# A change to a kernel

A Trainium2 kernel in raw Bass. Each change is traced through the code before it is run; then its result is given, and at the end why.

## The inputs

From the reference program:

~~~python
D_MODEL = 1024
BATCH = 1
SEQ = 512
DEPTH = 1
A_HEADS = 8
A_KV_HEADS = 2
A_HEAD_DIM = 64
WINDOW = 128
BLOCK = 128
N_BUCKETS = 32
MAX_DISTANCE = 128
B_HEADS = 4
B_KEY_DIM = 64
B_VAL_DIM = 128
B_RANK = 16
GATE_TAU = 16.0
CHUNK = 64
N_GROUPS = 4
EXPERTS_PER_GROUP = 8
TOP_K = 2
D_EXPERT = 256
EPS = 1e-6
NEG_INF = -1e30
IN_SPLITS = (
    A_HEADS * A_HEAD_DIM,
    A_KV_HEADS * A_HEAD_DIM,
    A_KV_HEADS * A_HEAD_DIM,
    B_HEADS * B_KEY_DIM,
    B_HEADS * B_KEY_DIM,
    B_HEADS * B_VAL_DIM,
    B_HEADS * B_VAL_DIM,
    B_RANK,
    D_MODEL,
    D_MODEL,
)
IN_WIDTH = sum(IN_SPLITS)
kernel_name = "hybrid_swa_gla_hier_moe_encoder"
_drawn_inputs = setup_inputs
def setup_inputs(seed: int = 0) -> dict:
    key = jax.random.key(seed)
    ks = jax.random.split(key, 22)
    f32 = jnp.float32
    def nrm(k, shape, scale):
        return jax.random.normal(k, shape, f32) * scale
    bk = B_HEADS * B_KEY_DIM
    return {
        "x": nrm(ks[0], (BATCH, SEQ, D_MODEL), 1.0),
        "w_in": nrm(ks[1], (DEPTH, D_MODEL, IN_WIDTH), D_MODEL ** -0.5),
        "rel_bias": nrm(ks[2], (N_BUCKETS, A_HEADS), 0.5),
        "attn_sink": nrm(ks[3], (DEPTH, A_HEADS), 0.5),
        "gla_wr_fwd": nrm(ks[4], (DEPTH, B_RANK, bk), B_RANK ** -0.5),
        "gla_br_fwd": nrm(ks[5], (DEPTH, bk), 0.1),
        "gla_wr_bwd": nrm(ks[6], (DEPTH, B_RANK, bk), B_RANK ** -0.5),
        "gla_br_bwd": nrm(ks[7], (DEPTH, bk), 0.1),
        "gla_norm": 1.0 + nrm(ks[8], (DEPTH, B_VAL_DIM), 0.01),
        "w_branch_a": nrm(ks[9], (DEPTH, A_HEADS * A_HEAD_DIM, D_MODEL), (A_HEADS * A_HEAD_DIM) ** -0.5),
        "w_branch_b": nrm(ks[10], (DEPTH, B_HEADS * B_VAL_DIM, D_MODEL), (B_HEADS * B_VAL_DIM) ** -0.5),
        "w_out": nrm(ks[11], (DEPTH, D_MODEL, D_MODEL), D_MODEL ** -0.5),
        "norm_mix": 1.0 + nrm(ks[12], (DEPTH, D_MODEL), 0.01),
        "norm_ffn": 1.0 + nrm(ks[13], (DEPTH, D_MODEL), 0.01),
        "router_group_w": nrm(ks[14], (DEPTH, D_MODEL, N_GROUPS), D_MODEL ** -0.5),
        "router_group_b": nrm(ks[15], (DEPTH, N_GROUPS), 0.01),
        "router_expert_w": nrm(ks[16], (DEPTH, D_MODEL, N_GROUPS * EXPERTS_PER_GROUP), D_MODEL ** -0.5),
        "router_expert_b": nrm(ks[17], (DEPTH, N_GROUPS * EXPERTS_PER_GROUP), 0.01),
        "expert_w_gate": nrm(ks[18], (DEPTH, N_GROUPS, EXPERTS_PER_GROUP, D_MODEL, D_EXPERT), D_MODEL ** -0.5),
        "expert_w_up": nrm(ks[19], (DEPTH, N_GROUPS, EXPERTS_PER_GROUP, D_MODEL, D_EXPERT), D_MODEL ** -0.5),
        "expert_w_down": nrm(ks[20], (DEPTH, N_GROUPS, EXPERTS_PER_GROUP, D_EXPERT, D_MODEL), D_EXPERT ** -0.5),
        "norm_final": 1.0 + nrm(ks[21], (D_MODEL,), 0.01),
    }
def setup_inputs(seed=0):
    import zlib
    import numpy as np
    out = dict(_drawn_inputs(seed))
    spreads = {}
    factors = {'attn_sink': 28.272,
     'gla_br_bwd': 2.861,
     'gla_norm': 17.917,
     'router_group_b': 44.267,
     'router_expert_b': 14.642,
     'norm_final': 30.056,
     'rel_bias': 2.855,
     'norm_ffn': 4.923}
    for name, (base, spread) in spreads.items():
        noise = np.random.default_rng([zlib.crc32(name.encode()), seed]).standard_normal(out[name].shape)
        drawn = base * np.exp(spread * noise) if base else spread * noise
        out[name] = __import__('jax').numpy.asarray(drawn.astype(out[name].dtype))
    for name, factor in factors.items():
        out[name] = (out[name] * factor).astype(out[name].dtype)
    return out
~~~

## The kernel

This version passes the check below. Parts that the changes do not touch are left out, as marked.

~~~python
import math
from contextlib import ExitStack
import numpy as np
import concourse.bass as bass
from concourse import mybir
F32 = mybir.dt.float32
F32R = mybir.dt.float32r
BF16 = mybir.dt.bfloat16
I32 = mybir.dt.int32
U32 = mybir.dt.uint32
ALU = mybir.AluOpType
ACT = mybir.ActivationFunctionType
AX = mybir.AxisListType.X
P = 128
SEQ = 512
D = 1024
NT = SEQ // P
KC = D // P
# ... lines 19 to 27 left out
EXPERTS = NG * NE
FE = 256
# ... lines 30 to 39 left out
GATE_A, GATE_B = TOK0 + TOKW, TOK0 + TOKW + D
SLOTS = 64
PAIRS = EXPERTS // 2
LAST = PAIRS - 2
# ... lines 44 to 47 left out
for _name, _w in (("ident", P), ("triF", P), ("triB", P), ("exF", P), ("exB", P),
                  ("incl", P), ("before", P), ("ones", P), ("iota", P), ("ind", 2), ("key4", NG), ("key8", NE),
                  ("e512", EXPERTS), ("tokval", 2 * NT), ("thr", (ROUNDS - 1) * PAIRS)):
# ... lines 51 to 53 left out
def constants():
    c = np.zeros((P, CONST_W), np.float32)
    s, t = np.arange(P)[:, None], np.arange(P)[None, :]
    put = {
# ... lines 58 to 71 left out
        "thr": np.broadcast_to(np.repeat(SLOTS * np.arange(1, ROUNDS), PAIRS), (P, (ROUNDS - 1) * PAIRS)),
# ... lines 73 to 89 left out
def hybrid_encoder(nc, x, w_in, rel_bias, attn_sink, wr_f, br_f, wr_b, br_b, gla_norm, w_a, w_b, w_out,
                   norm_mix, norm_ffn, rg_w, rg_b, re_w, re_b, e_gate, e_up, e_down, norm_final,
                   c_mat, c_onehot, c_mask, out):
    hn_dram = nc.dram_tensor("hn_rows", (SEQ, D), F32).ap()
    z_dram = nc.dram_tensor("expert_rows", (2 * SEQ, D), F32).ap()
    v_dram = nc.dram_tensor("bias_by_distance", (HEADS, 512), F32).ap()
    ctx = ExitStack()
    with ctx:
        def sb(name, shape, dt=F32):
            return ctx.enter_context(nc.sbuf_tensor(name, shape, dt))
        def sem(name):
            return ctx.enter_context(nc.semaphore(name))
        cst = sb("cst", [P, CONST_W])
        K = {n: cst[:, a:b] for n, (a, b) in CONST.items()}
        rw = sb("rw", [P, KC, NG + EXPERTS])
        rb = sb("rb", [P, NG + EXPERTS])
        sink = sb("sink", [P, HEADS])
        gn = sb("gn", [P, GV])
        gcol = sb("gcol", [P, KC])
# ... lines 109 to 115 stand in the diff
        half = sb("half", [P, GH])
        lg = sb("lg", [P, NT, NG + EXPERTS])
        rs = sb("rs", [P, 8, NT])
        selb = sb("selb", [P, NT, EXPERTS], BF16)
        beforeb, onesb = sb("beforeb", [P, P], BF16), sb("onesb", [P, P], BF16)
        place = sb("place", [P, 2 * NT])
        pi = sb("pi", [P, 5, 2 * NT], I32)
        pf = sb("pf", [P, 2, 2 * NT])
        wts = sb("wts", [P, 2, NT])
        ztab, gtab = sb("ztab", [P, P], I32), sb("gtab", [P, P], I32)
        zcol, gcolm = sb("zcol", [P, 3], I32), sb("gcolm", [P, 3], I32)
        cnt = sb("cnt", [1, EXPERTS + PAIRS])
        acti = sb("acti", [1, P], I32)
        actf = sb("actf", [1, P])
        def place_at(at, name, width, dt=F32):
            with ExitStack() as gap:
                if at:
                    gap.enter_context(nc.sbuf_tensor(f"below_{name}", [P, at], F32))
                return gap.enter_context(nc.sbuf_tensor(name, [P, width], dt))
        WSLOT = 2 * (3 * D * FE) // P
        PART = WSLOT // 6
        XH, XL = 0, KC * 512
        YA = XL + KC * 512
        TOK = YA + 2 * GRP * 512
# ... lines 140 to 142 left out
        xh, xl = (v3(place_at(a_, n_, KC * 512, F32R), 512) for a_, n_ in ((XH, "x_high"), (XL, "x_low")))
        yah, yal = (v3(place_at(YA + i_ * 2048, n_, 2048, F32R), 512) for i_, n_ in enumerate(("ya_high", "ya_low")))
        tok = v3(place_at(TOK, "tok", NT * TOKW), TOKW)
        x_in = v3(place_at(YA, "x_in", NT * D), D)
        junk, junk_d = (place_at(TOK + HEADS * BAND + i_ * D, f"squares{i_}", D) for i_ in range(2))
        at_ = REST
# ... lines 149 to 171 left out
        at_ = REST
# ... lines 173 to 189 left out
        MG = at_
        mg = v3(place_at(at_, "merged", KC * 512), 512)
        at_ += KC * 512
        YB = at_
        ybh, ybl = (v3(place_at(at_ + i_ * 2048, n_, 2048, F32R), 512) for i_, n_ in enumerate(("yb_high", "yb_low")))
        at_ += 4096
        RING2 = at_
        wh2, wl2 = (v3(place_at(at_ + i_ * 2048, n_, 2048, F32R), 1024) for i_, n_ in enumerate(("w2_high", "w2_low")))
        at_ += 4096
        raw2 = v3(place_at(at_, "w2", 2048), 1024)
        at_ += 2048
# ... lines 201 to 206 stand in the diff
        hn_st = v3(place_at(MG, "hn_st", NT * D), D)
        gffn = place_at(YA + 2 * WSLOT, "gffn", D)[:, :]
        x2 = v3(place_at(YB, "x2", NT * D), D)
        hnT = v3(place_at(0, "hnT", KC * 512), 512)
        hot = place_at(0, "hot", 2 * NT * 2 * P, F32R)[:, :].rearrange("p (k a n) -> p k a n", k=2 * NT, a=2)
        ra = place_at(2048, "ra", NT * EXPERTS)[:, :].rearrange("p (t e) -> p t e", t=NT)
        r4 = place_at(2048 + NT * EXPERTS, "r4", 6 * NT * NE)[:, :].rearrange("p (k t i) -> p k t i", k=6, t=NT)
        sel = place_at(3000, "sel", 2 * NT * EXPERTS)[:, :].rearrange("p (k t e) -> p k t e", k=2, t=NT)
        root = place_at(3840, "root", P, F32R)[:, :]
# ... lines 216 to 236 stand in the diff
        zdiag = place_at(spare + 2 * SEQ, "zdiag", 4 * P)[:, :].rearrange("p (t w n) -> p t w n", t=2, w=2)
        assert spare + 2 * SEQ + 4 * P <= YA + 2 * WSLOT
        win = place_at(3840 + P, "slot_weights_in", 4 * NT)[:, :].rearrange("p (k i) -> p k i", i=2)
        lastw = place_at(3840 + P + 4 * NT, "last_weights", 4 + 2 * NT)
        wslot, tokf, rel4 = lastw[:, 0:2], lastw[:, 2:4], v3(lastw[:, 4:4 + 2 * NT], NT)
        bank = [ctx.enter_context(nc.psum_tensor(f"bank{i}", [P, 512], F32)) for i in range(8)]
        names = """ident_in const_in norm_in onehot_in small_in rows_in0 rows_in1 rows_in2 rows_in3 v_out toep_in res_in gain_in
            raw1_in0 raw1_in1 hi_done lo_done w_used mh_done ml_done
            v_done vrow_done gc_done gcol_done
            mean_done ssA_done ssD_done rstd_done xn_done xT_done xh_done xl_done q_hi q_lo k_hi k_lo tokp_done tok_out
            lg_done mx_done nmx_done exp_done norm_done pt_done ptT_out pv_done ya_hi ya_out
            rt_done rT_out z_done abs_done ln_done la_done dk_done dec_done cum_done ecum_done kd_done kend_done
# ... lines 249 to 260 stand in the diff
        TOK_ORDER = [0, 3, 1, 2]
        HALVES = 14
        jobs = [("q", 0), ("q", 1), ("k", 0)] + [("tok", g) for g in TOK_ORDER]
        assert HALVES == 2 * len(jobs)
# ... lines 265 to 287 left out
        for u, what in enumerate(units):
            total[u % 2] += 32 if what[:2] == ("branch", 0) else 16
            landed.append(total[u % 2])
        raw1_value, total1 = [], [0] * RAWS
        for k in range(2 * len(jobs)):
            total1[k % RAWS] += 32 if jobs[k // 2][0] == "q" else 16
            raw1_value.append(total1[k % RAWS])
        def unit_used(eng, u):
            kind, side, j = units[u]
            if kind == "gate":
                eng.wait_ge(s["gate_done"], KC * side + j + 1)
            elif kind == "branch":
# ... lines 300 to 308 stand in the diff
        d_rows = e_down.rearrange("e (p j) n -> p e (j n)", p=P)
        block = ctx.enter_context(nc.Block())
        def key_blocks(b):
            return list(range(max(0, b - 1), min(NT, b + 2)))
# ... lines 313 to 328 left out
        def _(sp):
# ... lines 330 to 364 left out
            def load_unit(u):
# ... lines 366 to 375 left out
                    d4 = dst.rearrange("p (c n) -> p c n", c=4)
                    for kv in range(2):
                        rows = w_a[kv * GRP * DH:(kv + 1) * GRP * DH, 256 * j:256 * (j + 1)]
                        sp.dma_start(d4[kv * DH:(kv + 1) * DH, :, :], rows.rearrange("(g d) n -> d g n", d=DH)).then_inc(to, 16)
# ... lines 380 to 395 stand in the diff
            sp.wait_ge(s["yt_done"], NT)
            sp.wait_ge(s["yt_in"], NT)
            sp.wait_ge(s["o_sq"], NT)
            sp.wait_ge(s["br_done"], KC)
            sp.dma_start(gffn, norm_ffn.partition_broadcast(P)).then_inc(s["gain_in"], 16)
            for u in range(FREE, len(units)):
# ... lines 402 to 412 stand in the diff
            store_rows(0)
# ... lines 414 to 432 stand in the diff
                    with sp.Fori(0, PAIRS) as j:
# ... lines 434 to 440 stand in the diff
                rows = z_dram[2 * P * t:2 * P * (t + 1), :].rearrange("(p w) n -> p w n", w=2)
                if t < NT - 1:
                    sp.dma_start(zt[:, t], rows).then_inc(s[f"rows_in{t}"], 16)
                    if t == 1:
# ... lines 445 to 448 left out
            for t in range(NT):
                sp.wait_ge(s["f_last"], t + 1)
                sp.dma_start(out[t * P:(t + 1) * P, :], x2[:, t, :]).then_inc(s["out_done"], 16)
            sp.wait_ge(s["out_done"], 16 * NT)
        @block.gpsimd
        def _(pool):
# ... lines 455 to 461 left out
            for t in range(NT):
                pool.wait_ge(s["ssD_done" if t % 2 else "ssA_done"], t // 2 + 1)
                inverse_root(rstd[:, t:t + 1], ss[:, t:t + 1], D).then_inc(s["rstd_done"], 1)
# ... lines 465 to 467 left out
            pool.dma_start(bias, bass.AP(v_dram.tensor, 0, [[1, P], [512, HEADS], [1, BAND]])
# ... lines 469 to 491 left out
                pool.wait_ge(s["o_sq"], b + 1)
                inverse_root(ors[:, b, :], oss[:, b, :], GV).then_inc(s["rstd_done"], 1)
            for t in range(NT):
                pool.wait_ge(s["ssA_done"], NT // 2 + t + 1)
# ... lines 496 to 508 stand in the diff
                pool.indirect_dma_start(out=xg[k], out_offset=None, in_=hn_dram,
                                        in_offset=bass.IndirectOffsetOnAxis(ap=gcolm[:, k:k + 1], axis=0),
                                        bounds_check=SEQ - 1, oob_is_err=False).then_inc(s[f"gathered{k}"], 16)
            def scatter(t, n, k):
                pool.wait_ge(s["y_outA"], n + 2)
                nc.gpsimd.tensor_copy(zcol[:, k:k + 1], ztab[:, bass.ds(t, 1)]).then_inc(s["zcol_done"], 1)
                pool.wait_ge(s["y_outD"], n + 2)
                pool.sem_inc(s["pool_step"], 1)
                pool.wait_ge(s["zcol_done"], n + 3)
                pool.sem_inc(s["pool_step"], 1)
                pool.indirect_dma_start(out=z_dram, out_offset=bass.IndirectOffsetOnAxis(ap=zcol[:, k:k + 1], axis=0),
# ... lines 520 to 543 stand in the diff
                pool.reg_mov(done, 0)
                with pool.Fori(0, ROUNDS - 1) as r:
                    with pool.Fori(0, PAIRS) as j:
                        act_ = pool.value_load(acti[0:1, bass.ds(PAIRS * r + j, 1)], min_val=0, max_val=1)
                        with pool.If(act_ > 0):
                            dv = pool.snap(done, min_val=0, max_val=P)
# ... lines 550 to 558 stand in the diff
            for t in range(NT):
                pool.wait_ge(s["ssA_done"], NT // 2 + NT + t + 1)
                inverse_root(rstd3[:, t:t + 1], ss3[:, t:t + 1], D).then_inc(s["rstd_done"], 1)
        @block.tensor
        def _(pe):
# ... lines 564 to 568 left out
            def product(out_, stat, mov, first, last):
                for q_, (a_, b_) in enumerate(THREE):
                    ins_ = mm(out_, stat[a_], mov[b_], start=first and q_ == 0, stop=last and q_ == 2)
# ... lines 572 to 817 left out
            def turn_hn(t):
                pe.wait_ge(s["hn_done"], t + 1)
                for c in range(KC):
                    ins = tr(bank[2 * t + c // 4][:, (c % 4) * P:(c % 4 + 1) * P], hn_st[:, t, c * P:(c + 1) * P])
                    if c % 4 == 3:
                        ins.then_inc(s["hT_done"], 1)
# ... lines 824 to 856 left out
            def turn_x(n, k, loads):
                pe.wait_ge(s[f"gathered{k}"], 16 * loads)
                xv = xg[k].rearrange("p (q c) -> p c q", c=KC)
                for c in range(KC):
# ... lines 861 to 869 stand in the diff
                    if m == 0 and c == KC // 2:
                        pe.wait_ge(s["xgt_outD"], n + 1)
                    for e in range(2):
                        ins = mm(bank[2][e * SLOTS:(e + 1) * SLOTS, m * FE:(m + 1) * FE], xgT[:, c, e * SLOTS:(e + 1) * SLOTS],
                                 gu[m][e][:, c], start=(c == 0), stop=(c == KC - 1), skip_group_check=True)
                ins.then_inc(s[("g_done", "u2_done")[m]], 1)
            def turn_h(n):
                pe.wait_ge(s["h_done"], n + 1)
                hv = h_sb.rearrange("p (q j) -> p j q", j=2)
# ... lines 879 to 888 stand in the diff
                    for j in range(2):
                        for e in range(2):
                            ins = mm(bank[4 + f][e * SLOTS:(e + 1) * SLOTS, :], hT[:, j, e * SLOTS:(e + 1) * SLOTS],
                                     dn[e][:, j, f * 512:(f + 1) * 512], start=(j == 0), stop=(j == 1), skip_group_check=True)
# ... lines 893 to 914 stand in the diff
                done = pe.alloc_register("pe_pairs_done")
                pe.reg_mov(done, 0)
                with pe.Fori(0, ROUNDS - 1) as r:
                    with pe.Fori(0, PAIRS) as j:
                        act_ = pe.value_load(acti[0:1, bass.ds(PAIRS * r + j, 1)], min_val=0, max_val=1)
# ... lines 920 to 944 stand in the diff
                                 gu[m][e][:, c], start=(c == 0), stop=(c == KC - 1), skip_group_check=True)
# ... lines 946 to 960 stand in the diff
                            ins = mm(bank[4 + f][e * SLOTS:(e + 1) * SLOTS, :], hT[:, j, e * SLOTS:(e + 1) * SLOTS],
                                     dn[e][:, j, f * 512:(f + 1) * 512], start=(j == 0), stop=(j == 1), skip_group_check=True)
                    ins.then_inc(s["ldn_done"], 1)
            def to_tokens(i, f, tt, more):
# ... lines 965 to 1002 left out
        def _(act):
            A = nc.scalar.activation
# ... lines 1005 to 1019 left out
            def split_high(k):
# ... lines 1021 to 1026 left out
                for raw, h, _ in half_pieces(k):
# ... lines 1028 to 1064 left out
            def exps(i):
# ... lines 1066 to 1073 left out
                A(esk[:, i % 2:i % 2 + 1], sink[:, h:h + 1], ACT.Exp, bias=nmx[:, i % 2:i % 2 + 1])
                A(p_sb[:, i % 2, 0:n], s_sb[:, i % 2, 0:n], ACT.Exp, bias=nmx[:, i % 2:i % 2 + 1],
                  accum_out=den[:, i % 2:i % 2 + 1]).then_inc(s["exp_done"], 1)
# ... lines 1077 to 1092 left out
            def gate_sigmoid(side, j):
                m = KC * side + j
                act.wait_ge(s["gate_done"], m + 1)
                if side == 1 and j >= 2:
                    act.wait_ge(s["merged"], j - 1)
# ... lines 1098 to 1121 left out
            def absolute(b):
                act.wait_ge(s["la_done"], b + 1)
                A(lnbuf[:, b, :], bank[ZB[b]][:, :], ACT.Abs).then_inc(s["abs_done"], 1)
                if b == NT - 1:
                    act.wait_ge(s["abs_done"], NT)
                    n_ = step(A(lnbuf, lnbuf, ACT.Exp, scale=-1.0))
                    act.wait_ge(s["act_step"], n_)
# ... lines 1129 to 1162 left out
            def merged_high(j):
                if j == 0:
                    act.wait_ge(s["gate_done"], 2 * KC)
                act.wait_ge(s["merged"], j + 1)
# ... lines 1167 to 1196 left out
            for i in range(NT + 2):
# ... lines 1198 to 1200 left out
                if i >= 2:
                    t = i - 2
                    act.wait_ge(s["hT_done"], 2 * t + 1)
# ... lines 1204 to 1209 left out
            def x_evac(n):
                act.wait_ge(s["xt_done"], 2 * n + 1)
                A(xgT[:, 0:4, :], bank[0][:, :].rearrange("p (c n) -> p c n", c=4), ACT.Copy).then_inc(s["xgt_outA"], 1)
            def silu(n):
                act.wait_ge(s["u2_done"], n + 1)
                A(h_silu, bank[2][:, 0:FE], ACT.Silu).then_inc(s["silu2_done"], 1)
            def y_evac(n, k, waits):
                act.wait_ge(s["dn_done"], 2 * n + 1)
                if waits is not None:
                    act.wait_ge(s[f"scattered{k}"], 16 * waits)
                A(y_sb[k][:, 0:512], bank[4][:, :], ACT.Copy).then_inc(s["y_outA"], 1)
            def act_body(n, k, waits, following=True):
                silu(n)
                if following:
                    x_evac(n + 1)
                y_evac(n, k, waits)
# ... lines 1226 to 1238 stand in the diff
                done = act.alloc_register("act_pairs_done")
                act.reg_mov(done, 0)
                with act.Fori(0, ROUNDS - 1) as r:
                    with act.Fori(0, PAIRS) as j:
                        act_ = act.value_load(acti[0:1, bass.ds(PAIRS * r + j, 1)], min_val=0, max_val=1)
                        with act.If(act_ > 0):
                            dv = act.snap(done, min_val=0, max_val=P)
# ... lines 1246 to 1252 stand in the diff
                A(xgT[:, 0:4, :], bank[0][:, :].rearrange("p (c n) -> p c n", c=4), ACT.Copy).then_inc(s["lx_out"], 1)
            def last_silu(i):
                act.wait_ge(s["lu_last"], i + 1)
                A(h_silu, bank[2][:, 0:FE], ACT.Silu).then_inc(s["lsilu_done"], 1)
            def last_high(i):
# ... lines 1258 to 1274 left out
        def _(dve):
# ... lines 1276 to 1340 left out
            V.tensor_copy(beforeb[:], K["before"]).then_inc(s["cb_done"], 1)
            V.tensor_copy(onesb[:], K["ones"]).then_inc(s["cb_done"], 1)
            def maxima(i):
# ... lines 1344 to 1354 left out
                V.tensor_tensor_reduce(s_sb[:, i % 2, 0:n], bank[i % 2][:, 0:n], bias[:, h, band], 1.0,
                                       sink[:, h:h + 1], ALU.add, ALU.max, mx[:, i % 2:i % 2 + 1]).then_inc(s["mx_done"], 1)
                dve.wait_ge(s["mx_done"], i + 1)
                V.tensor_scalar(nmx[:, i % 2:i % 2 + 1], mx[:, i % 2:i % 2 + 1], -1.0, None, ALU.mult).then_inc(s["nmx_done"], 1)
            def normalise(i):
# ... lines 1360 to 1362 left out
                link(V.tensor_tensor(den[:, j:j + 1], den[:, j:j + 1], esk[:, j:j + 1], ALU.add))
                link(V.reciprocal(den[:, j:j + 1], den[:, j:j + 1]))
                V.tensor_scalar(p_sb[:, j, 0:n], p_sb[:, j, 0:n], den[:, j:j + 1], None, ALU.mult).then_inc(s["norm_done"], 1)
# ... lines 1366 to 1460 left out
            def merge(side, jj):
# ... lines 1462 to 1467 left out
                if side == 1:
                    for j in (2 * jj, 2 * jj + 1):
                        dve.wait_ge(s["mul_done"], KC + j + 1)
                        V.tensor_tensor(mg[:, j, :], mg[:, j, :], sigB[j % 2][:, :], ALU.add).then_inc(s["merged"], 1)
# ... lines 1472 to 1522 left out
            def router_in(t):
                dve.wait_ge(s["hT_done"], 2 * t + 2)
# ... lines 1525 to 1580 left out
            V.tensor_scalar(pi[:, 3, :], pi[:, 0, :], 2, (ROUNDS - 1) * PAIRS, ALU.logical_shift_right, ALU.bitwise_and)
# ... lines 1582 to 1596 left out
            for k in range(2 * NT):
                V.tensor_scalar(win[:, k, :], K["iota"][:, LAST:PAIRS], pf[:, 1, k:k + 1],
# ... lines 1599 to 1603 left out
            nr = (ROUNDS - 1) * PAIRS
            link(V.tensor_tensor(actf[:, 0:nr].rearrange("p (r j) -> p r j", j=PAIRS),
                                 cnt[:, EXPERTS:].unsqueeze(1).to_broadcast([1, ROUNDS - 1, PAIRS]),
                                 K["thr"][0:1, :].rearrange("p (r j) -> p r j", j=PAIRS), ALU.is_gt))
            link(V.tensor_reduce(actf[:, nr:nr + 1], actf[:, 0:nr], AX, ALU.max))
            V.tensor_copy(acti[:, 0:nr + 1], actf[:, 0:nr + 1]).then_inc(s["act_done"], 1)
            def x_evac(n):
                dve.wait_ge(s["xt_done"], 2 * n + 2)
                V.tensor_copy(xgT[:, 4:8, :], bank[1][:, :].rearrange("p (c n) -> p c n", c=4)).then_inc(s["xgt_outD"], 1)
            def hidden(n):
                dve.wait_ge(s["silu2_done"], n + 1)
                V.tensor_tensor(h_sb, h_silu, bank[2][:, FE:2 * FE], ALU.mult).then_inc(s["h_done"], 1)
            def h_evac(n):
                dve.wait_ge(s["ht_done"], n + 1)
                V.tensor_copy(hT, bank[3][:, 0:2 * P].rearrange("p (j n) -> p j n", j=2)).then_inc(s["hTs_done"], 1)
            def y_evac(n, k, waits):
                dve.wait_ge(s["dn_done"], 2 * n + 2)
                if waits is not None:
                    dve.wait_ge(s[f"scattered{k}"], 16 * waits)
                V.tensor_copy(y_sb[k][:, 512:1024], bank[5][:, :]).then_inc(s["y_outD"], 1)
            def dve_body(n, k, waits, following=True):
                hidden(n)
                if following:
                    x_evac(n + 1)
                h_evac(n)
                y_evac(n, k, waits)
            dve.wait_ge(s["ws_done"], 1)
# ... lines 1631 to 1643 stand in the diff
                dve.reg_mov(done, 0)
                with dve.Fori(0, ROUNDS - 1) as r:
                    with dve.Fori(0, PAIRS) as j:
                        act_ = dve.value_load(acti[0:1, bass.ds(PAIRS * r + j, 1)], min_val=0, max_val=1)
                        with dve.If(act_ > 0):
                            dv = dve.snap(done, min_val=0, max_val=P)
                            n = LAST + dv
# ... lines 1651 to 1657 stand in the diff
                V.tensor_copy(xgT[:, 4:8, :], bank[1][:, :].rearrange("p (c n) -> p c n", c=4)).then_inc(s["lx_out"], 1)
            def last_owner(i):
                for tt in range(NT):
                    V.tensor_scalar(owner[:, i, tt * P:(tt + 1) * P], K["iota"], rel4[:, i, tt:tt + 1], None, ALU.is_equal
# ... lines 1662 to 1678 left out
            link(V.tensor_copy(tokf, gtab[:, LAST:PAIRS]))
# ... lines 1680 to 1698 left out
            def final_add(t, w):
# ... lines 1700 to 1702 left out
                else:
                    dve.wait_ge(s["f_add"], 2 * t + 1)
                V.scalar_tensor_tensor(out=x2[:, t, :], in0=zt[:, t, w, :], scalar=wts[:, w, t:t + 1], in1=x2[:, t, :],
                                       op0=ALU.mult, op1=ALU.add).then_inc(s["f_add"], 1)
            def final_acc(t):
                if t < 2:
                    dve.wait_ge(s["f_add"], 2 * t + 2)
                for f in range(2):
                    accumulate(1, t, f, 2 * NT + (2 * f + t if t < 2 else 2 * t + f) + 1)
            def final_norm(t):
                dve.wait_ge(s["rstd_done"], 3 * NT + t + 1)
                V.scalar_tensor_tensor(out=x2[:, t, :], in0=x2[:, t, :], scalar=rstd3[:, t:t + 1], in1=gfin,
                                       op0=ALU.mult, op1=ALU.mult).then_inc(s["f_last"], 1)
# ... lines 1716 to 1736 left out
        return a.reshape((EXPERTS,) + a.shape[3:])
    if name in ("rel_bias", "norm_final"):
        return a
    return a.reshape(a.shape[1:])
# ... lines 1741 to 1747 stand in the diff
    args = [nc.dram_tensor(n, a.shape, mybir.dt.from_np(a.dtype), kind="ExternalInput").ap() for n, a in arrays.items()]
    out = nc.dram_tensor("out", (SEQ, D), F32, kind="ExternalOutput").ap()
    hybrid_encoder(nc, *args, out)
    r = run(nc, [arrays], core_ids=[0])
    return r.results[0]["out"].reshape(1, SEQ, D)
~~~

## The check

Each version is built for the chip and then run in the instruction-level simulator with its race detector on. The run must end, and the outputs must be finite and agree with the reference within bounds. A version can fail by a data race, a semaphore race, a deadlock, NaN or inf, wrong values, a read of memory that it has not written, or a refusal by the build. The simulator fills memory that was never written with NaN and refuses most reads of bytes that still belong to an earlier tile.

## Change 1, to the kernel above

~~~diff
--- before.py
+++ after.py
@@ -109,7 +109,8 @@
         ss, rstd = sb("ss", [P, NT]), sb("rstd", [P, NT])
         ss2, rstd2 = sb("ss2", [P, NT]), sb("rstd2", [P, NT])
         ss3, rstd3 = sb("ss3", [P, NT]), sb("rstd3", [P, NT])
-        mx, nmx, den, esk = (sb(n, [P, 2]) for n in ("mx", "nmx", "den", "esk"))
+        softmax = sb("softmax", [P, 4, 2])
+        mx, nmx, den, esk = (softmax[:, i_, :] for i_ in range(4))
         dec = sb("dec", [P, GH, 2 * NT])
         between = sb("between", [P, GH, NT - 1])
         oss, ors = sb("oss", [P, NT, GH]), sb("ors", [P, NT, GH])
@@ -201,6 +202,7 @@
         at_ = max(at_, END1)
         wr = place_at(at_, "wr", 512)[0:RANK + 1, :]
         sigB = [sigB0, place_at(at_, "sig1", 512)]
+        END_ALL = at_ + 512
         rT = e12_f[:, 3 * 512:4 * 512]
         lnbuf = kend
         mgh, mgl = (v3(place_at(a_, n_, KC * 512, F32R), 512) for a_, n_ in ((XH, "merged_high"), (XL, "merged_low")))
@@ -216,21 +218,25 @@
         ROOT = math.isqrt(NOWHERE // P)
         assert ROOT * ROOT * P == NOWHERE
         slot01 = place_at(YA, "slots01", 2 * WSLOT)
-        slot2a, slot2b = place_at(XL, "slot2a", 2 * PART), place_at(RING2, "slot2b", 3 * PART)
-        slot2c = place_at(YA + 2 * WSLOT, "slot2c", PART)
+        slot2a, slot2b = place_at(XL, "slot2a", 2 * PART), place_at(RING2, "slot2b", 5 * PART)
+        slot2c, slot2d = place_at(YA + 2 * WSLOT, "slot2c", PART), place_at(MG + 2 * D, "slot2d", PART)
         assert YA + 2 * WSLOT + PART <= MG
-        parts = [[slot01[:, k_ * WSLOT + i_ * PART:k_ * WSLOT + (i_ + 1) * PART] for i_ in range(6)] for k_ in range(2)]
-        parts.append([slot2a[:, 0:PART], slot2a[:, PART:2 * PART]]
-                     + [slot2b[:, i_ * PART:(i_ + 1) * PART] for i_ in range(3)] + [slot2c[:, :]])
-        xg = [place_at(MG + i_ * D, f"xg{i_}", D)[:, :] for i_ in range(3)]
+        assert RING2 + 4 * PART >= END_ALL
+        part0, part1 = ([slot01[:, (k_ + i_) * PART:(k_ + i_ + 1) * PART] for i_ in range(6)] for k_ in (0, 6))
+        behind = [slot2b[:, i_ * PART:(i_ + 1) * PART] for i_ in range(5)]
+        ring = (part0 + [behind[4], behind[3]] + behind[0:3] + [slot2c[:, :]] + part1
+                + [slot2a[:, i_ * PART:(i_ + 1) * PART] for i_ in range(2)] + [slot2d[:, :]])
+        R = len(ring)
+        EXTRA = 2 * 6
+        assert (6 * LAST) % R == 0 and R == EXTRA + 9
+        xg = [place_at(a_, n_, D)[:, :] for a_, n_ in ((MG, "xg0"), (MG + D, "xg1"), (XL, "xg_extra"))]
         xgT = v3(place_at(D, "xgT", D), P)
-        y_sb = [place_at(a_, n_, D)[:, :] for a_, n_ in ((0, "y0"), (2 * D, "y1"), (MG + 3 * D, "y2"))]
+        y_sb = [place_at(a_, n_, D)[:, :] for a_, n_ in ((0, "y0"), (2 * D, "y1"))]
         h_silu, h_sb = place_at(3 * D, "h_silu", FE)[:, :], place_at(3 * D + FE, "h_sb", FE)[:, :]
         hT = v3(place_at(3 * D + 2 * FE, "hT", 2 * P), P)
         zt = place_at(YA + WSLOT, "zt", NT * 2 * D)[:, :].rearrange("p (t w n) -> p t w n", t=NT, w=2)
         gfin = place_at(YA + WSLOT + NT * 2 * D, "gfin", D)[:, :]
         junk3 = place_at(YA + WSLOT + NT * 2 * D + D, "squares3", D)
-        assert [(LAST + i_) % 3 for i_ in range(2)] == [2, 0] and (LAST - 1) % 3 == 1
         ylast = [[place_at(XL + (2 * i_ + j_) * D, f"ylast{i_}{j_}", D, F32R)[:, :] for j_ in range(2)] for i_ in range(2)]
         spare = YA + WSLOT + NT * 2 * D + 2 * D
         owner = v3(place_at(spare, "owner", 2 * SEQ, F32R), SEQ)
@@ -249,12 +255,12 @@
             gt_done gt_out kt_out sc_done sc_out s_zero u_done u_out st_done o_done o_sq silu_done yt_in yt_done yb_hi yb_out
             gate_done br_done sig_done mul_done merged out_used wo_done x2_done hn_done hn_out
             hT_done hnT_outA hnT_outD rl_done rl_out rexp_in rexp_done selb_done cb_done rank_done hot_done root_done tab_done cnt_done tabs_done act_done
-            xg_zero zcol_done gathered0 gathered1 gathered2 xt_done xgt_outA xgt_outD gate_in0 gate_in1 gate_in2 up_in0 up_in1 up_in2 down_in0 down_in1 down_in2 g_done u2_done silu2_done h_done ht_done hTs_done dn_done
-            y_outA y_outD scattered0 scattered1 scattered2 gcolm_done moe_done f_add f_last out_done
+            xg_zero zcol_done gathered0 gathered1 gathered2 xt_done xgt_outA xgt_outD gate_in0 gate_in1 gate_in2 gate_in3 up_in0 up_in1 up_in2 up_in3 down_in0 down_in1 down_in2 down_in3 g_done u2_done silu2_done h_done ht_done hTs_done dn_done
+            y_outA y_outD scattered0 scattered1 gcolm_done moe_done f_add f_last out_done
             lx_done lx_out lu_last lsilu_done lh_done lht_done lhT_done ldn_done ltab_done ws_done ws_out
             ly_hi ly_lo comb_done f_acc dve_step act_step pool_step""".split()
         s = {n: sem(n) for n in names}
-        m_in = [[s[f"{m}{k}"] for m in ("gate_in", "up_in", "down_in")] for k in range(3)]
+        m_in = [[s[f"{m}{k}"] for m in ("gate_in", "up_in", "down_in")] for k in range(4)]
         raw1_in = [s[f"raw1_in{i}"] for i in range(RAWS)]
         raw2_in = raw1_in[0:2]
         w_rows = w_in.rearrange("(c p) n -> p c n", p=P)
@@ -300,9 +306,10 @@
                 eng.wait_ge(s["br_done"], KC * side + 2 * j + 2)
             else:
                 eng.wait_ge(s["out_used"], j + 1)
-        def slot_views(k):
-            gu = [[parts[k][2 * m + e].rearrange("p (c n) -> p c n", c=KC) for e in range(2)] for m in range(2)]
-            dn = [parts[k][4 + e].rearrange("p (j n) -> p j n", j=2) for e in range(2)]
+        def slot_views(first):
+            own = [ring[(first + i) % R] for i in range(6)]
+            gu = [[own[2 * m + e].rearrange("p (c n) -> p c n", c=KC) for e in range(2)] for m in range(2)]
+            dn = [own[4 + e].rearrange("p (j n) -> p j n", j=2) for e in range(2)]
             return gu, dn
         g_rows = e_gate.rearrange("e (p c) n -> p e (c n)", p=P)
         u_rows = e_up.rearrange("e (p c) n -> p e (c n)", p=P)
@@ -380,16 +387,17 @@
                 else:
                     sp.dma_start(dst.rearrange("p (c n) -> p c n", c=4),
                                  w_b.rearrange("(k p) n -> p k n", p=P)[:, :, 256 * j:256 * (j + 1)]).then_inc(to, 16)
-            def load_part(slot, pair, i):
-                m, e = i // 2, i % 2
-                sp.dma_start(parts[slot][i], (g_rows, u_rows, d_rows)[m][:, bass.ds(2 * pair + e, 1), :].rearrange(
-                    "p e n -> p (e n)")).then_inc(m_in[slot][m], 16)
-            def load_pair(slot, pair, waits):
+            def load_part(q):
+                pair, m, e = q // 6, q % 6 // 2, q % 2
+                sp.dma_start(ring[q % R], (g_rows, u_rows, d_rows)[m][:, 2 * pair + e, :]).then_inc(m_in[pair % 4][m], 16)
+            def load_extra(pair, waits):
                 for m in range(3):
                     waits(m)
                     for e in range(2):
-                        load_part(slot, pair, 2 * m + e)
+                        sp.dma_start(ring[EXTRA + 2 * m + e], (g_rows, u_rows, d_rows)[m][:, bass.ds(2 * pair + e, 1), :].rearrange(
+                            "p e n -> p (e n)")).then_inc(m_in[1][m], 16)
             sp.wait_ge(s["lo_done"], 2 * len(jobs))
+            load_part(6)
             FREE = 18
             for u in range(FREE):
                 load_unit(u)
@@ -402,11 +410,13 @@
                 load_unit(u)
                 k = u - FREE
                 if k < 12:
-                    load_part(k // 6, k // 6, k % 6)
+                    load_part(k if k < 6 else 6 + k)
                 if k == 8:
                     sp.wait_ge(s["br_done"], 2 * KC)
                 if 8 <= k < 8 + NT:
                     sp.dma_start(x2[:, k - 8, :], x[(k - 8) * P:(k - 7) * P, :]).then_inc(s["res_in"], 16)
+            sp.wait_ge(s["merged"], KC)
+            load_part(7)
             def store_rows(t):
                 sp.wait_ge(s["hn_done"], t + 1)
                 sp.dma_start(hn_dram[t * P:(t + 1) * P, :], hn_st[:, t, :]).then_inc(s["hn_out"], 16)
@@ -414,19 +424,22 @@
             store_rows(1)
             sp.wait_ge(s["wo_done"], 2 * NT)
             for t in range(2, NT):
-                load_part(2, 2, t - 2)
+                load_part(8 + t - 2)
                 store_rows(t)
-            for i in range(2, 6):
-                load_part(2, 2, i)
+            for q in (10, 11, 18, 19):
+                load_part(q)
+            sp.wait_ge(s["hn_out"], 16 * NT)
+            sp.wait_ge(s["hT_done"], 2 * NT)
+            load_part(20)
             def used(m, n):
                 sp.wait_ge(s[("g_done", "u2_done", "dn_done")[m]], (n + 1) * (2 if m == 2 else 1))
-            with sp.Fori(1, 5) as i:
-                for k in range(3):
-                    load_pair(k, 3 * i + k, lambda m: used(m, 3 * i + k - 3))
-            load_pair(0, PAIRS - 1, lambda m: used(m, PAIRS - 4))
+            for q in range(R, 6 * PAIRS):
+                used((q - R) % 6 // 2, (q - R) // 6)
+                load_part(q)
             sp.wait_ge(s["act_done"], 1)
             again = sp.value_load(acti[0:1, (ROUNDS - 1) * PAIRS:(ROUNDS - 1) * PAIRS + 1], min_val=0, max_val=1)
             with sp.If(again > 0):
+                used(2, LAST - 1)
                 done = sp.alloc_register("sp_pairs_done")
                 sp.reg_mov(done, 0)
                 with sp.Fori(0, ROUNDS - 1) as r:
@@ -434,7 +447,7 @@
                         act_ = sp.value_load(acti[0:1, bass.ds(PAIRS * r + j, 1)], min_val=0, max_val=1)
                         with sp.If(act_ > 0):
                             n = LAST + sp.snap(done, min_val=0, max_val=P)
-                            load_pair(1, j, lambda m: used(m, n - 1))
+                            load_extra(j, lambda m: used(m, n - 1))
                             sp.reg_add(done, done, 1)
             sp.wait_ge(s["moe_done"], 1)
             for t in range(NT):
@@ -496,13 +509,13 @@
                 inverse_root(rstd2[:, t:t + 1], ss2[:, t:t + 1], D).then_inc(s["rstd_done"], 1)
             pool.wait_ge(s["hn_out"], 16 * NT)
             pool.wait_ge(s["hT_done"], 2 * NT)
-            for k in range(3):
+            for k in range(2):
                 nc.gpsimd.memset(xg[k], 0.0).then_inc(s["xg_zero"], 1)
-            pool.wait_ge(s["xg_zero"], 3)
+            pool.wait_ge(s["xg_zero"], 2)
             pool.wait_ge(s["tabs_done"], 1)
             def gather(t, n, k, prev):
                 if prev:
-                    pool.wait_ge(s["xt_done"], 2 * n - 4)
+                    pool.wait_ge(s["xt_done"], 2 * n - 2)
                 nc.gpsimd.tensor_copy(gcolm[:, k:k + 1], gtab[:, bass.ds(t, 1)]).then_inc(s["gcolm_done"], 1)
                 pool.wait_ge(s["gcolm_done"], n + 1)
                 pool.sem_inc(s["pool_step"], 1)
@@ -520,24 +533,21 @@
                                         in_=y_sb[k], in_offset=None,
                                         bounds_check=2 * SEQ - 1, oob_is_err=False).then_inc(s[f"scattered{k}"], 16)
             gather(0, 0, 0, False)
-            gather(1, 1, 1, False)
             for i in range(PAIRS - LAST):
                 nc.gpsimd.tensor_copy(zcol[:, i:i + 1], ztab[:, LAST + i:LAST + i + 1]).then_inc(s["zcol_done"], 1)
                 pool.wait_ge(s["zcol_done"], i + 1)
                 pool.indirect_dma_start(out=z_dram, out_offset=bass.IndirectOffsetOnAxis(ap=zcol[:, i:i + 1], axis=0),
-                                        in_=xg[2], in_offset=None,
+                                        in_=xg[1], in_offset=None,
                                         bounds_check=2 * SEQ - 1, oob_is_err=False).then_inc(s["v_out"], 16)
             pool.wait_ge(s["v_out"], 48)
-            gather(2, 2, 2, False)
-            with pool.Fori(0, PAIRS // 3 - 1) as i:
-                for k in range(3):
-                    gather(3 * i + 3 + k, 3 * i + 3 + k, k, True)
-                    scatter(3 * i + k, 3 * i + k, k)
-            gather(PAIRS - 1, PAIRS - 1, 0, True)
-            for n in range(12, LAST):
-                scatter(n, n, n % 3)
-            for k in range(3):
-                pool.wait_ge(s[f"scattered{k}"], 16 * len(range(k, LAST, 3)))
+            gather(1, 1, 1, False)
+            gather(2, 2, 0, True)
+            for n in range(LAST):
+                if n + 3 < PAIRS:
+                    gather(n + 3, n + 3, (n + 3) % 2, True)
+                scatter(n, n, n % 2)
+            for k in range(2):
+                pool.wait_ge(s[f"scattered{k}"], 16 * (LAST // 2))
             again = pool.value_load(acti[0:1, (ROUNDS - 1) * PAIRS:(ROUNDS - 1) * PAIRS + 1], min_val=0, max_val=1)
             with pool.If(again > 0):
                 done = pool.alloc_register("pool_pairs_done")
@@ -550,9 +560,9 @@
                             n = LAST + dv
                             pool.wait_ge(s["xt_done"], 2 * n)
                             pool.sem_inc(s["pool_step"], 1)
-                            gather(PAIRS + PAIRS * r + j, n + 2, 1, False)
+                            gather(PAIRS + PAIRS * r + j, n + 2, 2, False)
                             scatter(PAIRS + PAIRS * r + j, n, 1)
-                            pool.wait_ge(s["scattered1"], 16 * dv + 16 * 6)
+                            pool.wait_ge(s["scattered1"], 16 * dv + 16 * (LAST // 2 + 1))
                             pool.sem_inc(s["pool_step"], 1)
                             pool.reg_add(done, done, 1)
             pool.sem_inc(s["moe_done"], 1)
@@ -861,9 +871,9 @@
                     ins = tr(bank[c // 4][:, (c % 4) * P:(c % 4 + 1) * P], xv[:, c, :])
                     if c % 4 == 3:
                         ins.then_inc(s["xt_done"], 1)
-            def gate_or_up(n, m, slot, loads):
-                gu, _ = slot_views(slot)
-                pe.wait_ge(m_in[slot][m], 32 * loads)
+            def gate_or_up(n, m, first, k, loads):
+                gu, _ = slot_views(first)
+                pe.wait_ge(m_in[k][m], 32 * loads)
                 for c in range(KC):
                     if m == 0 and c == 0:
                         pe.wait_ge(s["xgt_outA"], n + 1)
@@ -879,10 +889,10 @@
                 for j in range(2):
                     ins = tr(bank[3][:, j * P:(j + 1) * P], hv[:, j, :])
                 ins.then_inc(s["ht_done"], 1)
-            def down(n, slot, loads):
-                _, dn = slot_views(slot)
+            def down(n, first, k, loads):
+                _, dn = slot_views(first)
                 pe.wait_ge(s["hTs_done"], n + 1)
-                pe.wait_ge(m_in[slot][2], 32 * loads)
+                pe.wait_ge(m_in[k][2], 32 * loads)
                 pe.wait_ge(s["y_outA"], n + 1)
                 pe.wait_ge(s["y_outD"], n + 1)
                 for f in range(2):
@@ -893,22 +903,18 @@
                     ins.then_inc(s["dn_done"], 1)
             pe.wait_ge(s["x2_done"], 2 * NT)
             pe.wait_ge(s["tabs_done"], 1)
-            def pair(n, k, round_, following=True):
-                gate_or_up(n, 1, k, round_ + 1)
-                if following:
-                    k1, loads1 = (k + 1) % 3, round_ + 1 + (k + 1) // 3
-                    turn_x(n + 1, k1, loads1)
+            def weights_of(n):
+                return 6 * n, n % 4, n // 4 + 1
+            turn_x(0, 0, 1)
+            gate_or_up(0, 0, *weights_of(0))
+            for n in range(LAST):
+                gate_or_up(n, 1, *weights_of(n))
+                if n + 1 < LAST:
+                    turn_x(n + 1, (n + 1) % 2, (n + 1) // 2 + 1)
                 turn_h(n)
-                if following:
-                    gate_or_up(n + 1, 0, k1, loads1)
-                down(n, k, round_ + 1)
-            turn_x(0, 0, 1)
-            gate_or_up(0, 0, 0, 1)
-            with pe.Fori(0, 4) as i:
-                for k in range(3):
-                    pair(3 * i + k, k, i)
-            for n in range(12, LAST):
-                pair(n, n % 3, n // 3, following=(n < LAST - 1))
+                if n + 1 < LAST:
+                    gate_or_up(n + 1, 0, *weights_of(n + 1))
+                down(n, *weights_of(n))
             pe.wait_ge(s["act_done"], 1)
             again = pe.value_load(acti[0:1, (ROUNDS - 1) * PAIRS:(ROUNDS - 1) * PAIRS + 1], min_val=0, max_val=1)
             with pe.If(again > 0):
@@ -920,25 +926,25 @@
                         with pe.If(act_ > 0):
                             dv = pe.snap(done, min_val=0, max_val=P)
                             n = LAST + dv
-                            turn_x(n, 1, dv + 6)
-                            gate_or_up(n, 0, 1, dv + 6)
-                            gate_or_up(n, 1, 1, dv + 6)
+                            turn_x(n, 2, dv + 1)
+                            gate_or_up(n, 0, EXTRA, 1, dv + 5)
+                            gate_or_up(n, 1, EXTRA, 1, dv + 5)
                             turn_h(n)
-                            down(n, 1, dv + 6)
+                            down(n, EXTRA, 1, dv + 5)
                             pe.reg_add(done, done, 1)
             def last_turn(i):
-                k = (LAST + i) % 3
-                pe.wait_ge(s[f"gathered{k}"], 16 * ((LAST + i) // 3 + 1))
+                k = (LAST + i) % 2
+                pe.wait_ge(s[f"gathered{k}"], 16 * ((LAST + i) // 2 + 1))
                 xv = xg[k].rearrange("p (q c) -> p c q", c=KC)
                 for c in range(KC):
                     ins = tr(bank[c // 4][:, (c % 4) * P:(c % 4 + 1) * P], xv[:, c, :])
                     if c % 4 == 3:
                         ins.then_inc(s["lx_done"], 1)
             def last_gate_up(i, m):
-                k = (LAST + i) % 3
-                gu, _ = slot_views(k)
+                first, k, loads = weights_of(LAST + i)
+                gu, _ = slot_views(first)
                 pe.wait_ge(s["lx_out"], 2 * (i + 1))
-                pe.wait_ge(m_in[k][m], 32 * ((LAST + i) // 3 + 1))
+                pe.wait_ge(m_in[k][m], 32 * loads)
                 for c in range(KC):
                     for e in range(2):
                         ins = mm(bank[2][e * SLOTS:(e + 1) * SLOTS, m * FE:(m + 1) * FE], xgT[:, c, e * SLOTS:(e + 1) * SLOTS],
@@ -946,15 +952,15 @@
                 if m == 1:
                     ins.then_inc(s["lu_last"], 1)
             def last_down(i):
-                k = (LAST + i) % 3
-                _, dn = slot_views(k)
+                first, k, loads = weights_of(LAST + i)
+                _, dn = slot_views(first)
                 pe.wait_ge(s["lh_done"], i + 1)
                 hv = h_sb.rearrange("p (q j) -> p j q", j=2)
                 for j in range(2):
                     ins = tr(bank[3][:, j * P:(j + 1) * P], hv[:, j, :])
                 ins.then_inc(s["lht_done"], 1)
                 pe.wait_ge(s["lhT_done"], i + 1)
-                pe.wait_ge(m_in[k][2], 32 * ((LAST + i) // 3 + 1))
+                pe.wait_ge(m_in[k][2], 32 * loads)
                 for f in range(2):
                     for j in range(2):
                         for e in range(2):
@@ -1226,13 +1232,8 @@
             act.wait_ge(s["tab_done"], 1)
             act.sem_inc(s["y_outA"], 1)
             x_evac(0)
-            for k in range(3):
-                act_body(k, k, None)
-            with act.Fori(1, 4) as i:
-                for k in range(3):
-                    act_body(3 * i + k, k, i)
-            for n in range(12, LAST):
-                act_body(n, n % 3, n // 3, following=(n < LAST - 1))
+            for n in range(LAST):
+                act_body(n, n % 2, n // 2 if n >= 2 else None, following=(n < LAST - 1))
             act.wait_ge(s["act_done"], 1)
             again = act.value_load(acti[0:1, (ROUNDS - 1) * PAIRS:(ROUNDS - 1) * PAIRS + 1], min_val=0, max_val=1)
             with act.If(again > 0):
@@ -1246,7 +1247,7 @@
                             n = LAST + dv
                             x_evac(n)
                             silu(n)
-                            y_evac(n, 1, dv + 5)
+                            y_evac(n, 1, dv + LAST // 2)
                             act.reg_add(done, done, 1)
             def last_x(i):
                 act.wait_ge(s["lx_done"], 2 * i + 1)
@@ -1631,13 +1632,8 @@
             V.tensor_copy(wslot, bank[6][:, 0:2]).then_inc(s["ws_out"], 1)
             dve.sem_inc(s["y_outD"], 1)
             x_evac(0)
-            for k in range(3):
-                dve_body(k, k, None)
-            with dve.Fori(1, 4) as i:
-                for k in range(3):
-                    dve_body(3 * i + k, k, i)
-            for n in range(12, LAST):
-                dve_body(n, n % 3, n // 3, following=(n < LAST - 1))
+            for n in range(LAST):
+                dve_body(n, n % 2, n // 2 if n >= 2 else None, following=(n < LAST - 1))
             again = dve.value_load(acti[0:1, nr:nr + 1], min_val=0, max_val=1)
             with dve.If(again > 0):
                 done = dve.alloc_register("dve_pairs_done")
@@ -1651,7 +1647,7 @@
                             x_evac(n)
                             hidden(n)
                             h_evac(n)
-                            y_evac(n, 1, dv + 5)
+                            y_evac(n, 1, dv + LAST // 2)
                             dve.reg_add(done, done, 1)
             def last_x(i):
                 dve.wait_ge(s["lx_done"], 2 * i + 2)
@@ -1741,7 +1737,7 @@
 def kernel(**inputs):
     import concourse.bacc as bacc
     from concourse.bass_utils import run_bass_kernel_spmd as run
-    nc = bacc.Bacc("TRN2", target_bir_lowering=False, num_devices=1)
+    nc = bacc.Bacc("TRN2", target_bir_lowering=False, num_devices=1, dynamic_dma_scratch_size=4096)
     onehot, mask = bias_constants()
     arrays = {n: layout(n, inputs[n]) for n in _INS}
     arrays |= {"c_mat": constants(), "c_onehot": onehot, "c_mask": mask}
~~~

### Trace

1. The hunks in order.
- `mx, nmx, den, esk` become views of one `[P, 4, 2]` tensor.
- `END_ALL` marks the top of the staged region.
- The weights move from three six-part slots to a ring of parts. `slot2b` grows to five parts and `slot2d` is new. `xg[2]` moves to XL and `y2` goes.
- Semaphores: `gate_in3`, `up_in3`, `down_in3` added, `scattered2` removed.
- `slot_views(first)`, `load_part(q)` and `load_extra` are rewritten, and the SP order changes.
- Pool gathers and scatters alternate two buffers.
- The PE, ACT and DVE loops are unrolled, and the extra-round counts change.
- The DMA scratch becomes 4096.

2. Ring size. PAIRS = 16, LAST = 14, PART = 12288/6 = 2048 words. The list is 6+2+3+1+6+2+1 = 21 = R, so `R == EXTRA + 9` holds and 84 % 21 = 0. Indices: 0-5 part0, 6 `behind[4]`, 7 `behind[3]`, 8-10 `behind[0..2]`, 11 `slot2c`, 12-17 part1, 18-19 `slot2a`, 20 `slot2d`. Pair 14 takes 0-5 and pair 15 takes 6-11.

3. Does a ring load overwrite unread weights? `used((q - R) % 6 // 2, (q - R) // 6)` names the matrix and pair of part q-21. q=21 waits `g_done`>=1; q=25 waits `dn_done`>=2; q=60 (39: pair 6, m=1) waits `u2_done`>=7; q=95 (74: pair 12, m=1) waits `u2_done`>=13. Each count is raised by the last matmul of that matrix over both experts, and matmuls complete in program order, as the Trainium skill states. No part is overwritten early.

4. Can a four-way semaphore be met by another pair's load? Gate of pair n+4 starts at q-21 = 6n+3, behind `u2_done` of n, so gate(n)'s wait has passed. Up starts at 6n+5, behind `dn_done` of n. Down waits only for `g_done` of n+1, and PE issues `gate_or_up(n + 1, 0...)` before `down(n...)`. However, SP has already waited `dn_done` of n at 6n+4. Every wait of 32*loads needs both parts of its load and sees no later increment.

5. First loads. q 0-5 and 12-17 go to the addresses the old k loop wrote, at the same place. q 8-11, 18, 19 come after `wo_done` = 8; `slot2c` lies over `gffn`, and `store_rows(3)` has waited `hn_done` 4 by then. `slot2d` is MG+2D to MG+4D, inside `hn_st`; SP waits `hn_out` 64 and `hT_done` 8 first, covering the DMA and PE readers. q 7 overlies `sigB[1]` and the stage buffers: `sp.wait_ge(s["merged"], KC)` follows the add at j=7, the last reader of `sigB[1]`. q 6 runs early, but the assert on `END_ALL` puts it at or above RING2+4*PART, beyond those buffers. END1's own computation is left out.

6. Can SP at `merged` 8 block its own producers? All units are loaded in the loop before it, so DVE and PE can reach 8 without further SP work.

7. Pool gathers. Gather n waits `xt_done` >= 2n-2, which turn n-2 of the same buffer raises. Zero rows go out from `xg[1]`; `v_out` 48 precedes `gather(1, 1, 1, False)`. Trips: n=0 runs gather 3 (`xt_done` 4) and scatter 0; n=6 runs gather 9 (16), scatter 6; n=12 runs gather 15 (28, from turn 13) and scatter 12. Turn 13 is in PE trip 12 after down(11), which needs `y_outA` 12, y_evac(10), scatter 8. All of these come earlier, so no cycle forms.

8. Scatters. y_evac(n) waits 16*(n//2) on `scattered{n%2}`: n=2 needs 16 and n=13 needs 96 (1,3,5,7,9,11). `scatter` waits `y_outA` n+2 before rewriting its `zcol` column, so the previous descriptor read of that column is over. The pool ends on 16*7 for each.

9. Extra rounds. `gate_in1` has pairs 1,5,9,13: four loads, hence dv+5. `gathered2` starts at dv+1. `scattered1` has seven, so ACT waits dv+7 and pool waits dv+8 afterwards. `gcolm_done`: 16+dv+1 = n+3. Parts 12-17 are free after `used(2, LAST-1)`, `dn_done` 28.

10. `xg_extra` lies over ring part 18, which holds q=81, pair 13's second up part. Does `xt_done` 28 suffice for it? It does not, since turn 13 precedes up(13). The wait on `scattered1` 112 does: scatter 13 waits for y_evac(13), hence down(13). It is no longer memset, so skipped rows hold finite weights already written. Rows stay separate in the products, and scatter drops out-of-bounds rows. Whether empty slots carry out-of-bounds indices in `ztab` is in lines left out.

11. The tail. `gathered0` and `gathered1` each reach 8 loads, matching 16*((14+i)//2+1). Weights 14 and 15 wait `k` 2 and 3 with 4 loads: pairs 2,6,10,14 and 3,7,11,15. `zt` begins at 20480 = ring part 12 and `zdiag` ends by 32768, all part1, where nothing newer than pair 13 or an extra lies; `moe_done` follows. `ylast` covers parts 18-19, last used by pair 13 or, through `xg_extra`, by an extra round, before the last pairs on PE.

12. Space. MG is at least 34816 words, so RING2 is at least 43008 and the ring ends at 53248 words = 212992 bytes or above. 224 KiB less 4096 is 225280, leaving at most 12288 bytes. With the visible persistent tensors (`cst` near 5.3 KB if ROUNDS is 8, `rw` 1152, others) near 11.6-11.8 KB this fits narrowly, but REST and MG's exact value are left out, so the total cannot be formed. Shared `softmax` saves padding. Whether 4096 bytes of scratch bounds the 128-row indirect DMAs, the Trainium skill does not say as a count.

13. Operands. `softmax[:, i_, :]` gives `[P, 2]` per name, and all slices stay in range. `(...)[:, 2 * pair + e, :]` is `[P, 2048]`, matching a part. Engines and PSUM banks are unchanged.

14. Weighing. No ordering fault was found. The riskiest access is the early part 6 load, closed by `assert RING2 + 4 * PART >= END_ALL`; next is `slot2d`, closed by the `hn_out` and `hT_done` waits. The remaining doubt is a refusal over space. The forecast is a pass.

Verdict before the run: it passes the check (chance of passing: 77 in 100).

### Result

The version passed the check. It also gave the right result on a Trainium2 chip.

## Why change 1 passed

A near version failed with a data race:

~~~text
RaceCondition: Single-core race (core 0)
WRITE(slot2d) without proper synchronization with prior op READ(hn_st) which is PE instruction #1663, but this WRITE is only synchronized with PE instructions through #1662. The current op is SDMA packets on HWDGE queue of SP (qSPDynamicHW) engines 0,1,2,3,4,5,6,7,8,9,10,11,12,13,14,15 (#99 on engine 0).
Prior Instruction I-2851 :  PE Matmult wait:S[hn_done]>=3 out=[dt.float32@bank4_set:[[512, 128], [1, 128]]] in=[dt.float32@cst_set:[[1318, 128], [1, 128]], dt.float32@hn_st_set+2048:[[4096, 128], [1, 128]]] start_tensor_calc=True stop_tensor_calc=True is_transpose=True tile_size=(128, 128) tile_position=(0, 0) 
[cut]
~~~

From that version to this one:

~~~diff
--- before.py
+++ after.py
@@ -430,4 +430,5 @@
                 load_part(q)
             sp.wait_ge(s["hn_out"], 16 * NT)
+            sp.wait_ge(s["hT_done"], 2 * NT)
             load_part(20)
             def used(m, n):
@@ -439,4 +440,5 @@
             again = sp.value_load(acti[0:1, (ROUNDS - 1) * PAIRS:(ROUNDS - 1) * PAIRS + 1], min_val=0, max_val=1)
             with sp.If(again > 0):
+                used(2, LAST - 1)
                 done = sp.alloc_register("sp_pairs_done")
                 sp.reg_mov(done, 0)
~~~

It holds because `load_part(20)` fills `slot2d`, which lies at `MG + 2 * D`. That is the upper half of `hn_st`, the slices for t = 2 and t = 3. Those bytes have two kinds of reader: the stores of `store_rows`, and the PE transposes in `turn_hn`. `sp.wait_ge(s["hn_out"], 16 * NT)` covers only the stores. PE waits `hn_done` by itself, so a finished store says nothing about a transpose.

The line that closes it is `sp.wait_ge(s["hT_done"], 2 * NT)`. `turn_hn` raises `hT_done` twice per t, at c = 3 and c = 7, so 8 means that all four slices have been read.

The near version lacks that line. Its message names `WRITE(slot2d)` on the SP queue against `READ(hn_st)` by PE #1663, which waits `hn_done` >= 3, reads `hn_st` at offset 2048 and writes `bank4`. That is `turn_hn(2)` at c = 0, PE's first read of the overlapped half. SP was ordered with PE only through #1662.

The rule comes from the message and the code: a load over old bytes must be ordered after the reads of every engine that reads them.

The trace in hindsight. The forecast was right. Step 5 decided it: it placed `slot2d` on MG+2D to MG+4D inside `hn_st` and named both waits, "covering the DMA and PE readers"; the near version's message names `slot2d` against the PE reader. Recounted: R = 21, `hT_done` 8, `gcolm_done` n+3 = 17+dv, ring end at least 212992 bytes. Step 12's 5.3 KB for `cst` agrees with the message's stride of 1318 words, 5272 bytes. Step 14 ranked the part 6 load above `slot2d`; the near version's failure lies at `slot2d`. Steps 5 and 12 left END1, REST and MG's exact value open, and step 10 the indices of empty slots. The pass settles the space doubt and, with the chip's right result, the scratch doubt for these inputs.

To carry over. When a change loads new data early over a staging buffer, list every engine that reads the old bytes and check that the loading queue's waits cover each one's last read, by its own count or through an engine that has waited for it; a completed store of the buffer does not cover TensorE transposes of it.
